# A change to a kernel

A Trainium2 kernel in raw Bass. Each change is traced through the code before it is run; then its result is given, and at the end why.

## The inputs

From the reference program:

~~~python
D_MODEL = 1024
BATCH = 1
SEQ = 256
DEPTH = 1
DEC_BATCH = 8
DEC_SEQ = 1
PAST_LEN = 1024
PAGE_SIZE = 128
H_A = 8
DH_A = 64
Q_BLOCK = 128
FORGET_BIAS = 7.0
H_B = 4
DK_B = 64
DV_B = 128
GLA_RANK = 16
GLA_TAU = 16.0
GLA_CHUNK = 64
N_EXPERTS = 32
TOP_K = 4
D_FF = 1024
SWIGLU_LIMIT = 7.0
SWIGLU_ALPHA = 1.702
MOE_BLOCK = 128
RMS_EPS = 1e-6
W_A = H_A * DH_A
WK_B = H_B * DK_B
WV_B = H_B * DV_B
IN_SIZES = (W_A, W_A, W_A, H_A, WK_B, WK_B, WV_B, WV_B, GLA_RANK, D_MODEL, D_MODEL)
D_IN = sum(IN_SIZES)
kernel_name = "fox_gla_parallel_moe_adaln_step"
_drawn_inputs = setup_inputs
def setup_inputs(seed: int = 0) -> dict:
    key = jax.random.key(seed)
    ks = jax.random.split(key, 40)
    n_pages = PAST_LEN // PAGE_SIZE
    n_phys = (DEC_BATCH * n_pages * 5) // 4
    f32 = jnp.float32
    def nrm(k, shape, scale):
        return jax.random.normal(k, shape, f32) * scale
    L = DEPTH
    d = D_MODEL
    inputs = {
        "x_prompt": nrm(ks[0], (BATCH, SEQ, d), 1.0),
        "x_sample": nrm(ks[1], (DEC_BATCH, DEC_SEQ, d), 1.0),
        "c_prompt": nrm(ks[2], (BATCH, d), 1.0),
        "c_sample": nrm(ks[3], (DEC_BATCH, d), 1.0),
        "cache_k": nrm(ks[4], (L, n_phys, PAGE_SIZE, H_A, DH_A), 1.0),
        "cache_v": nrm(ks[5], (L, n_phys, PAGE_SIZE, H_A, DH_A), 1.0),
        "cache_logf": jax.nn.log_sigmoid(FORGET_BIAS + nrm(ks[6], (L, n_phys, PAGE_SIZE, H_A), 1.0)),
        "state_gla": nrm(ks[7], (L, DEC_BATCH, H_B, DK_B, DV_B), 0.5),
        "page_table": jax.random.permutation(ks[8], n_phys)[:DEC_BATCH * n_pages]
                          .reshape(DEC_BATCH, n_pages).astype(jnp.int32),
        "g_mix": 1.0 + nrm(ks[9], (L, d), 0.01),
        "g_ffn": 1.0 + nrm(ks[10], (L, d), 0.01),
        "g_final": 1.0 + nrm(ks[11], (d,), 0.01),
        "w_ada": nrm(ks[12], (L, d, 6 * d), 0.5 * d ** -0.5),
        "b_ada": nrm(ks[13], (L, 6 * d), 0.01),
        "w_in": nrm(ks[14], (L, d, D_IN), d ** -0.5),
        "b_f": FORGET_BIAS + nrm(ks[15], (L, H_A), 0.5),
        "w_alpha": nrm(ks[16], (L, GLA_RANK, WK_B), GLA_RANK ** -0.5),
        "b_alpha": nrm(ks[17], (L, WK_B), 0.5),
        "g_gla": 1.0 + nrm(ks[18], (L, WV_B), 0.01),
        "w_branch": nrm(ks[19], (L, W_A + WV_B, d), W_A ** -0.5),
        "w_o": nrm(ks[20], (L, d, d), d ** -0.5),
        "w_router": nrm(ks[21], (L, d, N_EXPERTS), d ** -0.5),
        "b_router": nrm(ks[22], (L, N_EXPERTS), 0.01),
        "w_gu": nrm(ks[23], (L, N_EXPERTS, d, 2 * D_FF), d ** -0.5),
        "b_gu": nrm(ks[24], (L, N_EXPERTS, 2 * D_FF), 0.01),
        "w_d": nrm(ks[25], (L, N_EXPERTS, D_FF, d), D_FF ** -0.5),
        "b_d": nrm(ks[26], (L, N_EXPERTS, d), 0.01),
    }
    return inputs
def setup_inputs(seed=0):
    import zlib
    import numpy as np
    out = dict(_drawn_inputs(seed))
    spreads = {}
    factors = {'cache_k': 6.706,
     'cache_v': 5.467,
     'cache_logf': 200.0,
     'g_mix': 3.969,
     'g_ffn': 13.88,
     'g_final': 187.055,
     'g_gla': 30.05,
     'b_router': 24.821,
     'b_gu': 100.561,
     'b_d': 200.0}
    for name, (base, spread) in spreads.items():
        noise = np.random.default_rng([zlib.crc32(name.encode()), seed]).standard_normal(out[name].shape)
        drawn = base * np.exp(spread * noise) if base else spread * noise
        out[name] = __import__('jax').numpy.asarray(drawn.astype(out[name].dtype))
    for name, factor in factors.items():
        out[name] = (out[name] * factor).astype(out[name].dtype)
    return out
~~~

## The kernel

This version passes the check below. Parts that the changes do not touch are left out, as marked.

~~~python
from contextlib import ExitStack
import concourse.bass as bass
import numpy as np
from concourse import mybir
F32 = mybir.dt.float32
I32 = mybir.dt.int32
U32 = mybir.dt.uint32
ALU = mybir.AluOpType
ACT = mybir.ActivationFunctionType
AX_X = mybir.AxisListType.X
P = 128
D = 1024
KT = D // P
TP = 256
NS = 8
T = TP + NS
HA, DH = 8, 64
WA = HA * DH
HB, DK, DV = 4, 64, 128
CH = 64
NCH = TP // CH
PAGES, PAGE, N_PHYS = 8, 128, 80
NE, TOPK, FF = 32, 4, 1024
CAP = 64
PAIRS = NE // 2
MAX_ROUNDS = -(-T // CAP)
EPS = 1e-6
LIMIT, ALPHA = 7.0, 1.702
SCALE = DH ** -0.5
TAU = 16.0
NEG = -1e30
EXP_CLAMP = 80.0
QA, KA, VA, FA = 0, 512, 1024, 1536
QB, KB, VB = 1544, 1800, 2056
# ... lines 35 to 42 stand in the diff
SLOTS = 6
SLOT = 528 * KT
EXPERT_SLOTS = [(len(ITEMS) + s) % SLOTS for s in range(SLOTS)]
VEC_ROWS = {"b_ada": (0, 48), "g_mix": (48, 8), "g_ffn": (56, 8), "g_final": (64, 8), "g_gla": (72, 4),
            "b_alpha": (76, 2)}
N_VEC = 78
N_SMALL = 800
def decoder_step(nc, x_prompt, x_sample, c_prompt, c_sample, cache_k, cache_v, cache_logf, state_gla,
                 page_table, g_mix, g_ffn, g_final, w_ada, b_ada, w_in, b_f, w_alpha, b_alpha, g_gla,
                 w_branch, w_o, w_router, b_router, w_gu, b_gu, w_d, b_d,
                 y_prompt, y_sample, k_prompt, v_prompt, logf_prompt, gla_prompt,
                 k_sample, v_sample, logf_sample, gla_sample):
    with ExitStack() as ctx:
        def sb(name, shape, dt=F32):
            return ctx.enter_context(nc.sbuf_tensor(name, shape, dt))
        def sem(name):
            return ctx.enter_context(nc.semaphore(name))
        ps = ctx.enter_context(nc.psum_tensor("ps", [P, 8, 512], F32))
        ring = sb("ring", [P, SLOTS, SLOT])
        ident = sb("ident", [P, P])
        ones = sb("ones", [P, P])
        before = sb("before", [P, P])
        after = sb("after", [P, P])
        causal = sb("causal", [P, 2 * P])
        keep_s_le_t = sb("keep_s_le_t", [CH, CH])
        slots_iota = sb("slots_iota", [P, CAP])
        vecT = sb("vecT", [P, N_VEC])
        b_f_col = sb("b_f_col", [HA, 1])
        w_alpha_sb = sb("w_alpha_sb", [16, 256])
        pages_row = sb("pages_row", [1, NS * PAGES], I32)
        pages_col = sb("pages_col", [NS * PAGES, 1], I32)
        modT = sb("modT", [P, 48, 9])
        cT = sb("cT", [P, KT, 32])
        gain1 = sb("gain1", [P, KT, 9])
        gain2 = sb("gain2", [P, KT, 9])
        xT = sb("xT", [P, KT, T])
        hT = sb("hT", [P, KT, T])
        tok = sb("tok", [P, 3, D])
        zone = sb("zone", [P, 10560])
        k_tok = sb("k_tok", [P, 3, WA])
        v_tok = sb("v_tok", [P, 2, WA])
        oT = sb("oT", [P, 4, T])
        attn = sb("attn", [P, 4, 384])
        gla_S = sb("gla_S", [P, NCH, 2, DV])
        neg_cum = sb("neg_cum", [P, T])
        f_tok = sb("f_tok", [P, 5, HA])
        dec_scores = sb("dec_scores", [P, HA * NS, PAGES])
        small = sb("small", [P, N_SMALL])
        def part(base, rows, off, *dims):
            n = int(np.prod(dims))
            ap = base[rows, off:off + n]
# ... lines 94 to 98 left out
        ALLP = slice(0, P)
# ... lines 100 to 116 left out
        al_x = part(zone, ALLP, 6336, 2, T)
# ... lines 118 to 198 left out
        vstep, astep, gstep = sem("vstep"), sem("astep"), sem("gstep")
        named = {}
        def sig(name):
            if name not in named:
                named[name] = sem("s_" + name)
            return named[name]
# ... lines 205 to 238 left out
        def _(pe):
            def vector_bank():
                n = len(v_index)
                if n >= 3:
                    pe.wait_ge(vector_free, n - 2)
                return ps[:, 2 + n % 3, :]
# ... lines 245 to 247 left out
            def scalar_bank():
# ... lines 249 to 251 left out
                return ps[:, n % 2, :]
# ... lines 253 to 270 left out
            bank = vector_bank()
            vector_filled(transpose(bank[:, 0:N_VEC], vec_rows), "vectors")
            pe.wait_ge(sig("c_silu"), 1)
            bank = vector_bank()
# ... lines 275 to 278 left out
            for k in range(KT):
                bank = vector_bank()
# ... lines 281 to 283 left out
            def modulate(first, bank, n_parts):
                for n in n_parts:
                    item = f"ada{first + n}"
                    arrived(pe, item)
                    w = slot_ap(item)[:, 0:4096].rearrange("p (k c) -> p k c", k=2)
                    for kk in range(2):
                        for q in range(4):
                            ins = pe.matmul(bank[32 * q:32 * q + 32, :], cT[:, 2 * n + kk, :],
                                            w[:, kk, q * 512:(q + 1) * 512], start=(n == 0 and kk == 0),
                                            stop=(n == 3 and kk == 1), skip_group_check=True)
                    if n < 3:
                        release(ins, item)
                    elif first == 4:
                        ins.then_inc(sig("mod1_full"), 1)
                        freed[item] = (sig("mod1_full"), 1)
                    else:
                        vector_filled(ins, f"mod{first // 4}")
                        freed[item] = (vector_full, len(v_index))
            def turn_modulation(n):
# ... lines 303 to 306 left out
                bank = vector_bank()
# ... lines 308 to 312 left out
            bank = vector_bank()
# ... lines 314 to 317 left out
            modulate(0, vector_bank(), range(4))
            turn_modulation(0)
            def project(item, col, width, name, last=False, free=True):
# ... lines 321 to 323 left out
                bank = vector_bank() if to_vector else scalar_bank()
# ... lines 325 to 333 left out
            def query_rows(b):
                if b >= 2:
                    pe.wait_ge(query_free, b - 1)
                ins = pe.matmul(ps[:, 5 + b % 2, :], ident[0:NS, b:b + 1].to_broadcast([NS, P]), q_rows,
# ... lines 338 to 345 left out
            bank = vector_bank()
# ... lines 347 to 360 left out
            for name, src in (("k", kT), ("v", vT)):
                from_scalar(f"{name}3")
                for t, (t0, tn) in enumerate(TOK_TILES):
                    bank = vector_bank()
# ... lines 365 to 369 left out
            bank = vector_bank()
# ... lines 371 to 376 left out
            bank = vector_bank()
# ... lines 378 to 381 left out
            def head_scores(h):
                i, half = h // 2, slice(64 * (h % 2), 64 * (h % 2) + 64)
                bank = vector_bank()
# ... lines 385 to 399 left out
            def head_values(h):
                from_scalar(f"turned{h}")
                if h % 2 == 0:
                    pv_bank[0] = vector_bank()
# ... lines 404 to 434 left out
            for i in range(2):
                bank = vector_bank()
# ... lines 437 to 443 left out
            bank = vector_bank()
# ... lines 445 to 447 left out
            modulate(4, ps[:, 7, :], [0, 1])
            pe.wait_ge(sig("tri"), 5)
            pe.wait_ge(sig("qg_kg"), 2)
            for i in range(2):
                for f in range(2):
                    half = slice(64 * f, 64 * f + 64)
                    bank = vector_bank()
# ... lines 455 to 459 left out
            bank = vector_bank()
# ... lines 461 to 463 left out
            modulate(4, ps[:, 7, :], [2])
# ... lines 465 to 471 left out
            for i in range(2):
                for c2 in range(2):
                    bank = vector_bank()
# ... lines 475 to 478 left out
            modulate(4, ps[:, 7, :], [3])
            pe.wait_ge(sig("qe"), 1)
            from_vector("kv11")
            for h in range(HB):
                i, f = h // 2, h % 2
                bank = vector_bank()
                for c in range(NCH):
                    ins = pe.matmul(bank[:, c * CH:(c + 1) * CH], vb_tok[:, c, h * DV:(h + 1) * DV],
                                    A_T[:, i, f, c * CH:(c + 1) * CH], start=True, stop=(c == 0))
                    if c:
                        ins = pe.matmul(bank[:, c * CH:(c + 1) * CH], gla_S[:, c - 1, i, :],
                                        qe[:, f, i * NCH + c, :], start=False, stop=True)
                vector_filled(ins, f"ob{h}")
            from_vector("past_lf")
            pe.wait_ge(sig("tri"), 5)
            bank = vector_bank()
            vector_filled(pe.matmul(bank[:, :], ones[:, :], past_lf.rearrange("p a b -> p (a b)"),
                                    start=True, stop=True), "page_sums")
            bank = vector_bank()
            vector_filled(pe.matmul(bank[:, :], after[:, :], past_lf.rearrange("p a b -> p (a b)"),
                                    start=True, stop=True), "in_page_suffix")
            gate_tiles = [(item, m) for item in ("ga0", "ga1", "gb0", "gb1") for m in range(4)]
            def gate_tile():
                item, m = gate_tiles.pop(0)
                if m == 0:
                    arrived(pe, item)
                project(item, WIN[item][0] + m * P, P, f"{item}_{m}", last=(m == 3))
            gate_tile()
            turn_modulation(1)
            gate_tile()
            from_vector("vb_rows")
            for b in range(NS):
                if b in (3, 6):
                    gate_tile()
                bank = vector_bank()
                vector_filled(pe.matmul(bank[:, :], ident[0:NS, b:b + 1].to_broadcast([NS, P]), vb_rows,
                                        start=True, stop=True), f"v_row{b}")
            gate_tile()
            from_vector("v_row7")
            state = slot_ap("state")[:, 0:NS * 2 * DV].rearrange("p (b i v) -> p b i v", b=NS, i=2)
            bank = vector_bank()
            out = bank[:, 0:64].rearrange("p (i f b) -> p i f b", i=2, f=2, b=16)[:, :, :, 0:NS]
            for b in range(NS):
                for i in range(2):
                    ins = pe.matmul(out[:, i, :, b], state[:, b, i, :], qb_new[:, i, b, :],
                                    start=True, stop=True)
            vector_filled(ins, "ob_new")
            freed["state"] = (vector_full, len(v_index))
            gate_tile()
            pe.wait_ge(sig("ob_sq"), 1)
            for h in range(HB):
# ... lines 530 to 536 stand in the diff
            gate_tile()
# ... lines 538 to 544 stand in the diff
            vector_filled(pe.matmul(bank[:, :], ones[:, :], dec_scores[:, :, :].rearrange("p a b -> p (a b)"),
                                    start=True, stop=True), "dec_sums")
            pe.wait_ge(sig("values_cleared"), 1)
            def cached_values(b):
                arrived(pe, f"V{b}")
                pe.wait_ge(sig(f"second_half_V{b}"), 16 * (PAGES // 2))
                if b >= 2:
                    pe.wait_ge(sig("masked"), b - 1)
                v = slot_ap(f"V{b}")[:, 0:PAGES * WA].rearrange("p (j c) -> p j c", j=PAGES)
                for j in range(PAGES):
                    row = 32 * (j % 4)
                    ins = pe.matmul(ps[row:row + HA, 5 + b % 2, :], dec_scores[:, b:HA * NS:NS, j], v[:, j, :],
                                    start=(j < 4), stop=(j >= 4), skip_group_check=True)
                release(ins, f"V{b}")
            def sum_values(b):
                pe.wait_ge(sig("masked"), b + 1)
                pe.matmul(ps[0:NS, 7, :], to_row[:, b, :], masked[:, b % 2, :], start=(b == 0),
                          stop=(b == NS - 1)).then_inc(sig("values_summed"), 1)
            for b in range(NS):
# ... lines 564 to 580 stand in the diff
            wb = [slot_ap(f"wb{n}")[:, 0:4096].rearrange("p (k c) -> p k c", k=4) for n in range(2)]
            for m in range(KT):
                for n, src in enumerate((oT[:, :, :], obT)):
                    bank = vector_bank()
                    for k in range(4):
                        ins = pe.matmul(bank[:, 0:T], wb[n][:, k, m * P:(m + 1) * P], src[:, k, :],
                                        start=(k == 0), stop=(k == 3))
                    vector_filled(ins, f"y{n}_{m}")
                if m == 0:
                    turn_modulation(2)
            freed["wb0"] = freed["wb1"] = (vector_full, len(v_index))
            pe.wait_ge(sig("mixed"), 1)
            arrived(pe, "wo0")
            arrived(pe, "wo1")
            wo = [slot_ap(f"wo{n}")[:, 0:4096].rearrange("p (k c) -> p k c", k=4) for n in range(2)]
            for m in range(KT):
                bank = vector_bank()
                for k in range(KT):
                    ins = pe.matmul(bank[:, 0:T], wo[k // 4][:, k % 4, m * P:(m + 1) * P], hT[:, k, :],
                                    start=(k == 0), stop=(k == KT - 1))
                vector_filled(ins, f"out{m}")
            freed["wo0"] = freed["wo1"] = (vector_full, len(v_index))
            def sum_squares(name, ready):
                pe.wait_ge(sig(ready), 1)
                bank = vector_bank()
                for k in range(KT):
                    ins = pe.matmul(bank[:, 0:T], ones[:, :], sq_zone[:, k, :], start=(k == 0), stop=(k == KT - 1))
                vector_filled(ins, name)
            sum_squares("x1_ss", "x1_sq")
            pe.wait_ge(sig("h2T"), 1)
            pe.wait_ge(sig("w_r"), 16)
            bank = vector_bank()
            for t, (t0, tn) in enumerate(TOK_TILES):
                for k in range(KT):
                    ins = pe.matmul(bank[0:tn, t * NE:(t + 1) * NE], hT[:, k, t0:t0 + tn], w_r[:, k, :],
                                    start=(k == 0), stop=(k == KT - 1))
            vector_filled(ins, "logits")
            for t, (t0, tn) in enumerate(TOK_TILES):
                for g in range(2):
                    bank = scalar_bank()
                    for k in range(4):
                        ins = transpose(bank[0:tn, k * P:(k + 1) * P], hT[:, 4 * g + k, t0:t0 + tn])
                    scalar_filled(ins, f"h2_tok{t}{g}")
            pe.wait_ge(sig("chosen"), 3)
            bank = vector_bank()
            for t, (t0, tn) in enumerate(TOK_TILES):
                for u in range(t):
                    pe.matmul(bank[0:tn, t * NE:(t + 1) * NE], ones[:, 0:tn], chosen[:, u, :],
                              start=(u == 0), stop=False)
                pe.matmul(bank[0:tn, t * NE:(t + 1) * NE], before[0:tn, 0:tn], chosen[0:tn, t, :],
                          start=(t == 0), stop=True)
# ... lines 632 to 636 left out
            bank = vector_bank()
# ... lines 638 to 642 left out
            for m in range(KT):
                bank = vector_bank()
                vector_filled(pe.matmul(bank[:, 0:T], b_d_sb[:, m * P:(m + 1) * P], gatesT, start=True, stop=True),
                              f"bias{m}")
            def gather(n):
                pe.wait_ge(sig("pick_ready"), n + 1)
                for k in range(KT):
                    out = ps[:, 6 + k // 4, (k % 4) * P:(k % 4 + 1) * P]
# ... lines 651 to 659 left out
            def gate_up(n, j, edge, first, between):
# ... lines 661 to 663 left out
                banks = ps[:, 2 * j:2 * j + 2, :]
# ... lines 665 to 685 left out
            def turn_hidden(n, j, first):
# ... lines 687 to 689 left out
                for k in range(KT):
                    ins = pe.matmul(ps[:, 4, k * CAP:(k + 1) * CAP], hid[:, k * P:(k + 1) * P],
                                    ident[0:CAP, 0:CAP], start=True, stop=True)
                ins.then_inc(sig("turned"), 1)
            def turn_put(n):
                pe.wait_ge(sig("put_ready"), n + 1)
                pe.wait_ge(sig("turn_read"), 3 * n + 2)
                for t, (t0, tn) in enumerate(TOK_TILES):
                    ins = transpose(ps[:, 4, t0:t0 + tn], put[0:tn, t, :])
                ins.then_inc(sig("turned"), 1)
            def down(n, j, edge, first):
# ... lines 701 to 704 left out
                for s in range(2):
                    w = expert_slot("dn", s, e, edge)[:, 0:4096].rearrange("p (k c) -> p k c", k=4)
                    for kk in range(4):
                        k = 4 * s + kk
                        for half in range(2):
                            ins = pe.matmul(ps[64 * half:64 * half + CAP, 5, :], hidT[:, k, :],
# ... lines 711 to 713 left out
            def combine(n, ms):
                for m in ms:
# ... lines 716 to 719 left out
                    pe.matmul(ps[:, 6 + m % 2, 0:T], ye_tok[:, m * P:(m + 1) * P], putT,
# ... lines 721 to 774 left out
        def _(act):
# ... lines 776 to 789 left out
            def take(name):
                act.wait_ge(scalar_full, a_index[name])
                return ps[:, (a_index[name] - 1) % 2, :]
# ... lines 793 to 870 left out
            gate_names = [f"{item}_{m}" for item in ("ga0", "ga1", "gb0", "gb1") for m in range(4)]
            def take_gates(n):
                for _ in range(n):
# ... lines 874 to 897 left out
            def take_gathered(n):
                for g in range(2):
                    act.wait_ge(sig("gathered"), 2 * n + g + 1)
                    nc.scalar.activation(xg[:, 4 * g:4 * g + 4, :].rearrange("p a b -> p (a b)"),
                                         ps[:, 6 + g, :], ACT.Copy).then_inc(sig("xg_ready"), 1)
# ... lines 903 to 905 left out
            def take_hidden(n, j):
                act.wait_ge(sig("turned"), 3 * n + 1 + j)
                nc.scalar.activation(hidT, ps[:, 4, :].rearrange("p (k c) -> p k c", c=CAP), ACT.Copy)\
                    .then_inc(sig("turn_read"), 1)
            def take_put(n):
                act.wait_ge(sig("turned"), 3 * n + 3)
                nc.scalar.activation(putT, ps[:, 4, 0:T], ACT.Copy).then_inc(sig("turn_read"), 1)
            def take_output(n, j, last):
                act.wait_ge(sig("slots_used"), down_done(n, j, last))
                for half in range(2):
                    ins = nc.scalar.activation(ye_tok[64 * j:64 * j + CAP, half * 512:(half + 1) * 512],
                                               ps[64 * half:64 * half + CAP, 5, :], ACT.Copy)
# ... lines 918 to 956 left out
        def _(dve):
            steps = [0]
            def chain(ins):
                steps[0] += 1
                ins.then_inc(vstep, 1)
                dve.wait_ge(vstep, steps[0])
            def take(name):
                dve.wait_ge(vector_full, v_index[name])
                return ps[:, 2 + (v_index[name] - 1) % 3, :]
# ... lines 966 to 979 left out
            chain(V.memset(neg_cum[:, :], 0.0))
# ... lines 981 to 988 left out
            chain(V.reciprocal(rstd, rstd))
# ... lines 990 to 994 left out
            def modulation_rows(n):
                give(V.tensor_copy(mod_rows, take(f"mod{n}")), f"mod{n}")
# ... lines 997 to 1003 left out
            def normed(gain, shift, g, scale):
                V.scalar_tensor_tensor(out=gain[:, :, :], in0=modT[:, scale:scale + KT, :], scalar=1.0,
                                       in1=across(vec[g], 9), op0=ALU.add, op1=ALU.mult)
                chain(V.tensor_tensor(hT[:, :, :], xT[:, :, :], row_t.unsqueeze(1).to_broadcast([P, KT, T]),
# ... lines 1008 to 1011 left out
                chain(V.tensor_tensor(hT[:, :, TP:T], hT[:, :, TP:T], gain[:, :, 1:9], ALU.mult))
                return V.tensor_tensor(hT[:, :, TP:T], hT[:, :, TP:T], modT[:, shift:shift + KT, 1:9], ALU.add)
            give(V.tensor_copy(row_t, take("rstd")[:, 0:T]), "rstd", then_read=True)
            modulation_rows(0)
            modulation(0)
            normed(gain1, 0, "g_mix", KT).then_inc(sig("hT"), 1)
            def keys_half(b, part_no):
                if part_no == 0:
                    arrived(dve, f"K{b}")
                    dve.wait_ge(query_full, b + 1)
                n = PAGES // 2
                kc = slot_ap(f"K{b}")[:, part_no * n * WA:(part_no + 1) * n * WA]\
                    .rearrange("p (j c) -> p j c", c=WA)
                ins = V.tensor_tensor(kc, kc, ps[:, 5 + b % 2, :].unsqueeze(1).to_broadcast([P, n, WA]), ALU.mult)
                if part_no == 1:
                    ins.then_inc(query_free, 1)
                    dve.wait_ge(query_free, b + 1)
                else:
                    chain(ins)
                V.tensor_reduce(dec_scores[:, b:HA * NS:NS, part_no * n:(part_no + 1) * n]
                                .rearrange("p h j -> p j h"),
                                kc.rearrange("p j (h d) -> p j h d", d=DH), AX_X, ALU.add)\
                    .then_inc(keys_used, 1)
# ... lines 1035 to 1041 left out
            for b in range(2):
                for part_no in range(2):
                    keys_half(b, part_no)
# ... lines 1045 to 1054 left out
            dve.wait_ge(sig("f_log"), 1)
            chain(V.tensor_tensor(fT, fT, f_nabs, ALU.subtract))
            chain(V.tensor_tensor_scan(neg_cum[0:HA, 0:TP], ones[0:HA, 0:1].to_broadcast([HA, TP]), fT[:, 0:TP],
                                       0.0, ALU.mult, ALU.subtract))
            V.tensor_copy(neg_cum[64:64 + HA, 0:TP], neg_cum[0:HA, 0:TP])
            V.tensor_tensor(f_diag, across(ident[0:HA, 0:HA], NS),
                            fT[:, TP:T].unsqueeze(1).to_broadcast([HA, HA, NS]), ALU.mult)\
                .then_inc(sig("neg_cum"), 1)
            bank = take("f_tok")
            V.tensor_copy(f_tok[:, 0:2, :], bank[:, 0:2 * HA].rearrange("p (t h) -> p t h", h=HA))
            V.tensor_copy(f_tok[0:NS, 2, :], bank[0:NS, 2 * HA:3 * HA])
            give(V.tensor_copy(f_tok[:, 3:5, :], bank[:, 3 * HA:5 * HA].rearrange("p (t h) -> p t h", h=HA)),
                 "f_tok", then_read=True)
            bank = take("new")
            V.tensor_copy(s_new, bank[:, 0:64].rearrange("p (h b) -> p h b", b=NS))
            give(V.tensor_copy(f_new, bank[:, 64:128].rearrange("p (h b) -> p h b", b=NS)), "new")
            dve.wait_ge(sig("tri"), 5)
            def head_mask(h):
                bank = take(f"scores{h}")
                if h >= 2:
                    dve.wait_ge(scalar_full, a_index[f"turned{h - 2}"])
                sc = attn[:, h % 2, :]
                V.scalar_tensor_tensor(out=sc[:, 0:P], in0=bank[:, 0:P], scalar=f_tok[:, 3, h:h + 1],
                                       in1=causal[:, P:2 * P], op0=ALU.subtract, op1=ALU.add)
                give(V.scalar_tensor_tensor(out=sc[:, P:3 * P], in0=bank[:, P:3 * P], scalar=f_tok[:, 4, h:h + 1],
                                            in1=causal[:, :], op0=ALU.subtract, op1=ALU.add),
                     f"scores{h}", then_read=True)
                V.tensor_reduce(row_max[:, 2 * h:2 * h + 1], sc[:, 0:P], AX_X, ALU.max)
                chain(V.tensor_reduce(row_max[:, 2 * h + 1:2 * h + 2], sc[:, P:3 * P], AX_X, ALU.max))
                V.tensor_scalar(row_max[:, 2 * h:2 * h + 2], row_max[:, 2 * h:2 * h + 2], -1.0, None, ALU.mult)\
                    .then_inc(sig("neg_max"), 1)
            def head_norm(h):
                dve.wait_ge(sig("exps"), h + 1)
                sc = attn[:, h % 2, :]
                chain(V.reciprocal(row_inv[:, 2 * h:2 * h + 2], row_sum[:, 2 * h:2 * h + 2]))
                V.tensor_scalar(sc[:, 0:P], sc[:, 0:P], row_inv[:, 2 * h:2 * h + 1], None, ALU.mult)
                V.tensor_scalar(sc[:, P:3 * P], sc[:, P:3 * P], row_inv[:, 2 * h + 1:2 * h + 2], None,
                                ALU.mult).then_inc(sig("probs"), 1)
            for s in range(12):
                if s < HA:
                    head_mask(s)
                if s % 2 == 1 and 3 <= s < HA + 3:
                    i = (s - 3) // 2
                    give(V.tensor_copy(oT[:, i, 0:TP], take(f"o{i}")[:, 0:TP]), f"o{i}")
                if s < HA:
                    head_norm(s)
                if s < 10:
                    keys_half(2 + s // 2, s % 2)
            for i in range(2):
                give(V.tensor_scalar(al_x[:, i, :], take(f"alpha{i}")[:, 0:T], vec["b_alpha"][:, i:i + 1], None,
# ... lines 1105 to 1113 stand in the diff
            chain(V.tensor_scalar(e_q.rearrange("p (i c) t -> p i (c t)", i=2), al_x[:, :, 0:TP], 1.0 / TAU, None,
                                  ALU.mult))
            for ic in range(2 * NCH):
                ins = V.tensor_tensor_scan(al_b[:, ic, :], ones[:, 0:CH], e_q[:, ic, :], 0.0, ALU.mult, ALU.add)
            chain(ins)
# ... lines 1119 to 1128 stand in the diff
                return ap.rearrange("p (i c) t -> p i c t", i=2)
            dve.wait_ge(sig("al_exp"), 2)
            V.tensor_tensor(by_tile(e_q), by_tile(e_q), qb_p, ALU.mult).then_inc(sig("qg_kg"), 1)
            V.tensor_tensor(by_tile(e_k), by_tile(e_k), kb_p, ALU.mult).then_inc(sig("qg_kg"), 1)
            V.tensor_tensor(al_d, al_b[:, :, CH - 1:CH].to_broadcast([P, 2 * NCH, CH]), al_b, ALU.subtract)\
                .then_inc(sig("al_rest"), 1)
            chain(V.memset(qe, 0.0))
            dve.wait_ge(sig("al_exp"), 3)
            for f in range(2):
                half = slice(64 * f, 64 * f + 64)
                ins = V.tensor_tensor(qe[half, f, :, :].rearrange("p (i c) t -> p i c t", i=2),
                                      by_tile(e_b[half, :, :]), qb_p[half, :, :, :], ALU.mult)
            ins.then_inc(sig("qe"), 1)
            dve.wait_ge(sig("rest_exp"), 1)
            V.tensor_tensor(by_tile(al_d), by_tile(al_d), kb_p, ALU.mult).then_inc(sig("kd"), 1)
            chain(V.memset(A_T, 0.0))
            keep = keep_s_le_t[:, :].bitcast(U32).unsqueeze(1).to_broadcast([CH, NCH, CH])
            for i in range(2):
                for f in range(2):
# ... lines 1148 to 1153 stand in the diff
                for c2 in range(2):
                    bank = take(f"kv{i}{c2}")
                    for c in (2 * c2, 2 * c2 + 1):
                        for f in range(2):
                            half = slice(64 * f, 64 * f + 64)
                            kv = bank[half, (c % 2) * 256 + f * DV:(c % 2) * 256 + (f + 1) * DV]
                            if c == 0:
                                ins = V.tensor_copy(gla_S[half, 0, i, :], kv)
                            else:
                                ins = V.scalar_tensor_tensor(out=gla_S[half, c, i, :], in0=gla_S[half, c - 1, i, :],
                                                             scalar=e_b[half, i * NCH + c, CH - 1:CH], in1=kv,
                                                             op0=ALU.mult, op1=ALU.add)
                        if c % 2 == 0:
                            chain(ins)
                        elif (i, c2) == (1, 1):
# ... lines 1169 to 1174 stand in the diff
            dve.wait_ge(sig("mod1_full"), 1)
            V.tensor_copy(mod_rows, ps[:, 7, :]).then_inc(sig("mod1_rows"), 1)
            give(V.tensor_copy(past_suffix, take("page_sums")[:, :].rearrange("p (a j) -> p a j", j=PAGES)),
                 "page_sums", then_read=True)
            for j in range(PAGES - 2, 0, -1):
                chain(V.tensor_tensor(past_suffix[:, :, j:j + 1], past_suffix[:, :, j:j + 1],
                                      past_suffix[:, :, j + 1:j + 2], ALU.add))
            dve.wait_ge(keys_used, 2 * NS)
            ds_ = dec_scores[:, :, :]
            give(V.tensor_tensor(ds_, ds_, take("in_page_suffix")[:, :].rearrange("p (a j) -> p a j", j=PAGES),
                                 ALU.add), "in_page_suffix", then_read=True)
            chain(V.tensor_tensor(ds_[:, :, 0:PAGES - 1], ds_[:, :, 0:PAGES - 1], past_suffix[:, :, 1:PAGES], ALU.add))
            chain(V.tensor_tensor(ds_, ds_, f_new.rearrange("p h b -> p (h b)").unsqueeze(2)
                                  .to_broadcast([P, HA * NS, PAGES]), ALU.add))
            chain(V.tensor_reduce(dec_max, ds_, AX_X, ALU.max))
            V.tensor_tensor(dec_max, dec_max, s_new.rearrange("p h b -> p (h b)"), ALU.max)\
                .then_inc(sig("dec_max"), 1)
            modulation(1)
            state = slot_ap("state")[:, 0:NS * 2 * DV].rearrange("p (b i v) -> p b i v", b=NS, i=2)
            arrived(dve, "state")
            dve.wait_ge(sig("a_new"), 1)
            chain(V.tensor_tensor(state, state, la_new.rearrange("p i b -> p b i").unsqueeze(3)
                                  .to_broadcast([P, NS, 2, DV]), ALU.mult))
            for f in range(2):
                half = slice(64 * f, 64 * f + 64)
                ins = V.tensor_copy(qb_new[half, :, :, f], qbT[half, :, TP:T])
            for b in range(NS):
                bank = take(f"v_row{b}")
                for i in range(2):
                    for f in range(2):
                        half, h = slice(64 * f, 64 * f + 64), 2 * i + f
                        ins = V.scalar_tensor_tensor(out=state[half, b, i, :], in0=bank[half, h * DV:(h + 1) * DV],
                                                     scalar=kbT[half, i, TP + b:TP + b + 1],
                                                     in1=state[half, b, i, :], op0=ALU.mult, op1=ALU.add)
                give(ins, f"v_row{b}")
            bank = take("ob_new")
            give(V.tensor_copy(obT[:, :, TP:T], bank[:, 0:64].rearrange("p (h b) -> p h b", h=4)[:, :, 0:NS]),
                 "ob_new", then_read=True)
            V.tensor_tensor(ob_sq, obT, obT, ALU.mult).then_inc(sig("ob_sq"), 1)
            for h in range(HB):
                give(V.tensor_scalar(ob_rs[:, h, :], take(f"ob_ss{h}")[:, 0:T], 1.0 / DV, EPS, ALU.mult, ALU.add),
                     f"ob_ss{h}", then_read=(h == HB - 1))
            bank = take("dec_maxT")
            give(V.tensor_reduce(dec_m, bank[0:64, 0:P], AX_X, ALU.max), "dec_maxT", then_read=True)
            V.tensor_scalar(dec_diag, ident[0:64, 0:64], dec_m, None, ALU.mult).then_inc(sig("dec_diag"), 1)
            give(V.tensor_copy(dec_top, take("dec_top")[:, 0:64]), "dec_top", then_read=True)
            V.tensor_tensor(ds_, ds_, dec_top.unsqueeze(2).to_broadcast([P, HA * NS, PAGES]), ALU.subtract)
            V.tensor_tensor(s_new, s_new, dec_top.rearrange("p (h b) -> p h b", b=NS), ALU.subtract)\
                .then_inc(sig("dec_shift"), 1)
            dve.wait_ge(sig("ob_rms"), 1)
            chain(V.reciprocal(ob_rs, ob_rs))
            chain(V.tensor_tensor(obT, obT, ob_rs, ALU.mult))
            for h in range(HB):
                ins = V.scalar_tensor_tensor(out=obT[:, h, :], in0=obT[:, h, :], scalar=vec["g_gla"][:, h:h + 1],
                                             in1=rbT[:, h, :], op0=ALU.mult, op1=ALU.mult)
            ins.then_inc(sig("gla_done"), 1)
            bank = take("dec_sums")
            dve.wait_ge(sig("dec_probs"), 1)
            inv = dec_inv.rearrange("p h b -> p (h b)")
            give(V.tensor_reduce(inv, bank[:, :].rearrange("p (a j) -> p a j", j=PAGES), AX_X, ALU.add), "dec_sums",
                 then_read=True)
            chain(V.tensor_tensor(inv, inv, s_new.rearrange("p h b -> p (h b)"), ALU.add))
            chain(V.reciprocal(inv, inv))
            p_new = s_new.rearrange("p (i f) b -> p i f b", f=2)
            inv4 = dec_inv.rearrange("p (i f) b -> p i f b", f=2)
            for f in range(2):
                half = slice(64 * f, 64 * f + 64)
                ins = V.tensor_tensor(o_new[half, :, :], vT[half, :, TP:T], p_new[half, :, f, :], ALU.mult)
            chain(ins)
            for b in range(NS):
                dve.wait_ge(*freed[f"V{b}"])
                V.tensor_tensor(masked[:, b % 2, :].rearrange("p (h d) -> p h d", h=HA),
                                ps[:, 5 + b % 2, :].rearrange("p (h d) -> p h d", h=HA),
# ... lines 1248 to 1260 stand in the diff
                give(V.tensor_tensor(gbT[:, m, :], take(f"y1_{m}")[:, 0:T], gbT[:, m, :], ALU.mult), f"y1_{m}",
                     then_read=True)
                ins = V.tensor_tensor(hT[:, m, :], hT[:, m, :], gbT[:, m, :], ALU.add)
                if m == 0:
                    modulation(2)
            ins.then_inc(sig("mixed"), 1)
            def residual(m, branch, gate, done, sample_tmp):
                V.tensor_tensor(sample_tmp, branch[:, TP:T], modT[:, gate + m, 1:9], ALU.mult)
                done(V.scalar_tensor_tensor(out=xT[:, m, 0:TP], in0=branch[:, 0:TP], scalar=modT[:, gate + m, 0:1],
                                            in1=xT[:, m, 0:TP], op0=ALU.mult, op1=ALU.add))
                return V.tensor_tensor(xT[:, m, TP:T], xT[:, m, TP:T], sample_tmp, ALU.add)
            for m in range(KT):
                ins = residual(m, take(f"out{m}")[:, 0:T], 16,
                               lambda i, m=m: give(i, f"out{m}", then_read=True), o_new[:, m % 4, :])
            ins.then_inc(sig("x1"), 1)
            def rms_row(name, rms_ready):
                give(V.tensor_scalar(row_t, take(name)[:, 0:T], 1.0 / D, EPS, ALU.mult, ALU.add), name,
                     then_read=True)
                dve.wait_ge(sig(rms_ready), 1)
                chain(V.reciprocal(row_t, row_t))
            rms_row("x1_ss", "x1_rms")
            normed(gain2, 24, "g_ffn", 32).then_inc(sig("h2T"), 1)
            bank = take("logits")
            dve.wait_ge(sig("b_r"), 16)
            for t, (t0, tn) in enumerate(TOK_TILES):
                ins = V.tensor_tensor(logits[0:tn, t, :], bank[0:tn, t * NE:(t + 1) * NE], b_r[0:tn, :], ALU.add)
            give(ins, "logits", then_read=True)
            for t, (t0, tn) in enumerate(TOK_TILES):
                lg = logits[0:tn, t, :]
                chain(V.max(out=top8[0:tn, t, :], in_=lg))
                V.tensor_copy(keys8[0:tn, t, 0:4], top8[0:tn, t, 0:4])
                chain(V.tensor_copy(keys8[0:tn, t, 4:8], top8[0:tn, t, 0:1].to_broadcast([tn, 4])))
                chain(V.match_replace(out=rest[0:tn, t, :], in_to_replace=keys8[0:tn, t, :], in_values=lg,
                                      imm_value=NEG))
                V.tensor_tensor(chosen[0:tn, t, :], rest[0:tn, t, :], lg, ALU.not_equal)\
                    .then_inc(sig("chosen"), 1)
                V.tensor_scalar(keys8[0:tn, t, 7:8], top8[0:tn, t, 0:1], -1.0, None, ALU.mult)\
                    .then_inc(sig("top_neg"), 1)
            for t, (t0, tn) in enumerate(TOK_TILES):
                dve.wait_ge(sig("top_exp"), t + 1)
                g = gates[0:tn, t, :]
                chain(V.tensor_tensor(g, logits[0:tn, t, :], chosen[0:tn, t, :], ALU.mult))
                chain(V.tensor_reduce(rstd[0:tn, t:t + 1], g, AX_X, ALU.add))
                chain(V.reciprocal(rstd[0:tn, t:t + 1], rstd[0:tn, t:t + 1]))
                V.tensor_scalar(g, g, rstd[0:tn, t:t + 1], None, ALU.mult).then_inc(sig("gates"), 1)
            bank = take("places")
            chain(V.tensor_reduce(rounds_f[:, 0:1], bank[:, 3 * NE:4 * NE], AX_X, ALU.max))
            for t, (t0, tn) in enumerate(TOK_TILES):
                ins = V.scalar_tensor_tensor(out=place[0:tn, t, :], in0=bank[0:tn, t * NE:(t + 1) * NE], scalar=1.0,
                                             in1=chosen[0:tn, t, :], op0=ALU.add, op1=ALU.mult)
# ... lines 1311 to 1313 left out
            chain(ins)
# ... lines 1315 to 1317 left out
            chain(ins)
            chain(V.tensor_reduce(rounds_f[:, 1:2], thresholds, AX_X, ALU.add))
# ... lines 1320 to 1335 left out
            def swiglu(n, j, first):
                e = 2 * n + j
                dve.wait_ge(sig("slots_used"), gu_done(n, j, first))
                V.tensor_scalar(gate_v, ps[0:CAP, 2 * j:2 * j + 2, :].rearrange("p a b -> p (a b)"),
                                LIMIT, None, ALU.min).then_inc(sig("gate_ready"), 1)
                V.tensor_scalar(hid, ps[64:64 + CAP, 2 * j:2 * j + 2, :].rearrange("p a b -> p (a b)"),
# ... lines 1342 to 1348 left out
            def add_pair(n):
                for m in range(KT):
                    dve.wait_ge(sig("combined"), n * KT + m + 1)
                    V.tensor_tensor(acc[:, m, :], acc[:, m, :], ps[:, 6 + m % 2, 0:T], ALU.add)\
# ... lines 1353 to 1385 left out
            for m in range(KT):
                ins = residual(m, acc[:, m, :], 40, chain, o_new[:, m % 4, :])
            ins.then_inc(sig("x2"), 1)
            rms_row("x2_ss", "x2_rms")
            chain(V.tensor_tensor(hT[:, :, :], xT[:, :, :], row_t.unsqueeze(1).to_broadcast([P, KT, T]), ALU.mult))
# ... lines 1391 to 1394 left out
        def _(sp):
# ... lines 1396 to 1398 left out
            def load(item):
                n = ITEMS.index(item)
                if n >= SLOTS:
                    before_ = ITEMS[n - SLOTS]
                    sp.wait_ge(*freed[before_])
                    if before_ == "state":
                        sp.wait_ge(sig("state_stored"), 16)
                s, _ = landing[item]
# ... lines 1407 to 1426 left out
                elif item == "state":
# ... lines 1428 to 1456 left out
            def load_expert(kind, e, number, edge, phase_one=False):
                for s in range(4 if kind == "gu" else 2):
                    slot, _ = expert_landing(kind, s, 0, edge)
# ... lines 1460 to 1486 left out
        def _(pool):
# ... lines 1488 to 1520 left out
            nc.gpsimd.dma_start(gla_sample[0].rearrange("b (i f) k v -> (f k) (b i) v", f=2),
                                slot_ap("state")[:, 0:NS * 2 * DV].rearrange("p (a v) -> p a v", v=DV))\
# ... lines 1523 to 1552 left out
~~~

## The check

Each version is built for the chip and then run in the instruction-level simulator with its race detector on. The run must end, and the outputs must be finite and agree with the reference within bounds. A version can fail by a data race, a semaphore race, a deadlock, NaN or inf, wrong values, a read of memory that it has not written, or a refusal by the build. The simulator fills memory that was never written with NaN and refuses most reads of bytes that still belong to an earlier tile.

## Change 1, to the kernel above

~~~diff
--- before.py
+++ after.py
@@ -35,8 +35,8 @@
 RB, ALR, GA, GB = 2568, 3080, 3096, 4120
 TOK_TILES = [(0, 128), (128, 128), (256, 8)]
 ITEMS = (["ada0", "ada1", "ada2", "ada3", "qa", "ka", "va", "fqk", "K0", "K1", "vb", "K2", "K3", "rb"]
-         + ["K4", "K5", "K6", "K7", "ada4", "ada5", "ada6", "ada7", "state", "ga0", "ga1", "gb0", "V0", "V1",
-            "V2", "V3", "gb1", "V4", "V5", "V6", "V7", "ada8", "ada9", "ada10", "ada11"]
+         + ["K4", "K5", "K6", "K7", "ada4", "ada5", "ada6", "ada7", "state", "ga0", "ga1", "V0", "V1",
+            "gb0", "V2", "V3", "gb1", "V4", "V5", "V6", "V7", "ada8", "ada9", "ada10", "ada11"]
          + ["wb0", "wb1", "wo0", "wo1"])
 WIN = {"qa": (QA, 512), "ka": (KA, 512), "va": (VA, 512), "fqk": (FA, 520), "vb": (VB, 512),
        "rb": (RB, 528), "ga0": (GA, 512), "ga1": (GA + 512, 512), "gb0": (GB, 512), "gb1": (GB + 512, 512)}
@@ -530,7 +530,6 @@
                 bank = vector_bank()
                 vector_filled(pe.matmul(bank[:, 0:T], ones[:, :], ob_sq[:, h, :], start=True, stop=True),
                               f"ob_ss{h}")
-            gate_tile()
             pe.wait_ge(sig("dec_max"), 1)
             bank = vector_bank()
             vector_filled(transpose(bank[0:64, 0:P], dec_max), "dec_maxT")
@@ -538,7 +537,6 @@
             pe.wait_ge(sig("dec_diag"), 1)
             bank = vector_bank()
             vector_filled(pe.matmul(bank[:, 0:64], ones[0:64, :], dec_diag, start=True, stop=True), "dec_top")
-            gate_tile()
             gate_tile()
             pe.wait_ge(sig("dec_probs"), 1)
             bank = vector_bank()
@@ -564,17 +562,15 @@
                 cached_values(b)
                 if b:
                     sum_values(b - 1)
-                if b % 2 == 1:
+                for _ in range({1: 2, 2: 2, 3: 4}.get(b, 0)):
                     gate_tile()
-            gate_tile()
             sum_values(NS - 1)
-            gate_tile()
+            modulate(8, vector_bank(), range(4))
             pe.wait_ge(sig("o_rows"), 1)
             bank = vector_bank()
             for i in range(4):
                 ins = transpose(bank[:, i * NS:(i + 1) * NS], o_rows[:, i * P:(i + 1) * P])
             vector_filled(ins, "o_past")
-            modulate(8, vector_bank(), range(4))
             arrived(pe, "wb0")
             arrived(pe, "wb1")
             pe.wait_ge(sig("oT"), 1)
@@ -1105,9 +1101,8 @@
                                      ALU.add), f"alpha{i}", then_read=True)
             V.scalar_tensor_tensor(out=al_nabs, in0=al_x, scalar=-1.0, in1=al_x, op0=ALU.mult, op1=ALU.min)\
                 .then_inc(sig("al_nabs"), 1)
-            V.tensor_scalar(al_x, al_x, 0.0, None, ALU.min)
+            chain(V.tensor_scalar(al_x, al_x, 0.0, None, ALU.min))
             give(V.tensor_copy(vb_rows, take("vb_rows")[0:NS, :]), "vb_rows")
-            keys_half(NS - 1, 0)
             dve.wait_ge(sig("al_log"), 1)
             chain(V.tensor_tensor(al_x, al_x, al_nabs, ALU.subtract))
             V.tensor_scalar(la_new, al_x[:, :, TP:T], 1.0 / TAU, None, ALU.mult).then_inc(sig("la_new"), 1)
@@ -1119,10 +1114,6 @@
             chain(V.tensor_tensor(al_d, al_b, al_b[:, :, CH // 2 - 1:CH // 2].to_broadcast([P, 2 * NCH, CH]),
                                   ALU.subtract))
             V.tensor_scalar(al_d, al_d, EXP_CLAMP, -EXP_CLAMP, ALU.min, ALU.max).then_inc(sig("al_d"), 1)
-            keys_half(NS - 1, 1)
-            for b in range(2):
-                ins = V.memset(ps[:, 5 + b, :], 0.0)
-            ins.then_inc(sig("values_cleared"), 1)
             qb_p = qbT[:, :, 0:TP].rearrange("p i (c t) -> p i c t", t=CH)
             kb_p = kbT[:, :, 0:TP].rearrange("p i (c t) -> p i c t", t=CH)
             def by_tile(ap):
@@ -1148,6 +1139,7 @@
                     bank = take(f"A{i}{f}")
                     give(V.copy_predicated(A_T[:, i, f, :].rearrange("p (c t) -> p c t", t=CH), keep,
                                            bank[0:CH, 0:TP].rearrange("p (c t) -> p c t", t=CH)), f"A{i}{f}")
+            keys_half(NS - 1, 0)
             give(V.tensor_copy(past_lf, take("past_lf")[:, :].rearrange("p (a j) -> p a j", j=PAGES)), "past_lf",
                  then_read=True)
             for i in range(2):
@@ -1169,6 +1161,10 @@
                             give(ins, f"kv{i}{c2}")
                         else:
                             give(ins, f"kv{i}{c2}", then_read=True)
+            keys_half(NS - 1, 1)
+            for b in range(2):
+                ins = V.memset(ps[:, 5 + b, :], 0.0)
+            ins.then_inc(sig("values_cleared"), 1)
             dve.wait_ge(sig("stored_early"), 16 * 6)
             for h in range(HB):
                 give(V.tensor_copy(obT[:, h, 0:TP], take(f"ob{h}")[:, 0:TP]), f"ob{h}")
@@ -1248,13 +1244,13 @@
                                 across(head_of_row, DH), ALU.mult).then_inc(sig("masked"), 1)
             dve.wait_ge(sig("values_summed"), NS)
             V.tensor_copy(o_rows, ps[0:NS, 7, :]).then_inc(sig("o_rows"), 1)
+            modulation_rows(2)
             o_past = take("o_past")[:, 0:4 * NS].rearrange("p (i b) -> p i b", b=NS)
             give(V.tensor_tensor(o_new, o_new, o_past, ALU.add), "o_past", then_read=True)
             for f in range(2):
                 half = slice(64 * f, 64 * f + 64)
                 ins = V.tensor_tensor(oT[half, :, TP:T], o_new[half, :, :], inv4[half, :, f, :], ALU.mult)
             ins.then_inc(sig("oT"), 1)
-            modulation_rows(2)
             dve.wait_ge(scalar_free, a_index["gb1_3"])
             for m in range(KT):
                 give(V.tensor_tensor(hT[:, m, :], take(f"y0_{m}")[:, 0:T], gaT[:, m, :], ALU.mult), f"y0_{m}")
~~~

### Trace

1. The hunks in order.
 - `ITEMS`: gb0 moves from index 25 to 27; V0 and V1 become 25 and 26. The length stays 43, so `EXPERT_SLOTS` is unchanged.
 - PE: one `gate_tile()` goes after the `ob_ss` loop and one after `dec_top`.
 - PE value loop: gate tiles become 2, 2, 4 at b = 1, 2, 3; the two later ones go. `modulate(8, ...)` moves ahead of the `o_rows` wait.
 - DVE: the `al_x` clip gets `chain`; `keys_half(7, 0)` moves after the A_T copies; `keys_half(7, 1)` and the two bank memsets move after `kv11`.
 - DVE: `modulation_rows(2)` moves ahead of the `o_past` take.

2. Does the tile list still empty exactly? `gate_tiles` has 16 entries. Before the value loop: one, one after `turn_modulation(1)`, two at b = 3 and 6 of the v_rows, one after them, one after `ob_new`, one after `dec_maxT`, one after `dec_top`: 8, exactly ga0 and ga1. The loop adds 2 + 2 + 4 = 8. The sum is 16, with gb1_3 last, so `a_index["gb1_3"]` still names the last gate.

3. Can the ring wait on itself? Item n waits for n-6.
 - ga0 (23) waits for K7 (17), V0 for ada5, V1 for ada6, gb0 (27) for ada7, whose `freed` is `mod1_full`.
 - V2 (28) waits for state (22), as before; V3 for ga0, released at tile 3; gb1 (30) for ga1, released at tile 7, before the value loop.
 - V4 waits for V0, V5 for V1, V6 (33) for gb0, released at b = 2, V7 for V2.
 - ada8 to ada11 wait for V3, gb1, V4, V5; wb0 and wb1 for V6 and V7; wo0 and wo1 for ada8 and ada9.
 Every release precedes the use on PE. The second-half issuers' code is left out.

4. Does the late K7 block anything? PE reaches ga0 only after `in_page_suffix`. DVE reaches `keys_half(7, 1)` after `kv11`, and nothing PE needs up to `kv11` comes from ga0. ada4 to ada7 need K3's successors up to K5 only, and state needs K6. `keys_used` still reaches 16 before `dve.wait_ge(keys_used, 2 * NS)`.

5. Are banks 5 and 6 safe? Query 7 is in bank 6. Inside `keys_half(7, 1)` the multiply increments `query_free`, and DVE waits for 8 before the reduce, so the PSUM read has finished before the memset. Bank 5 was last read for b = 6. `modulate(4)` uses bank 7 and `vector_bank` banks 2 to 4. `cached_values` follows `pe.wait_ge(sig("values_cleared"), 1)`. No collision.

6. Which DVE dependencies lost their spacer? The Trainium skill's VectorE page says DRAIN does not make a same-engine read-after-write safe. The clip of `al_x` used to have the chain inside `keys_half` behind it; its own `chain` now covers the subtract. For `al_d`, the clip signals ACT, and DVE waits for `al_exp` >= 2 before rewriting it; the exponents needed the clip. The reduce into `dec_scores` is covered by `keys_used`.

7. Does the modulation swap keep the bank order? PE fills dec_sums, mod2, o_past; DVE takes them in that order. `modulate(8)` does not need `o_rows`; DVE signals `o_rows` before waiting for mod2. No cycle. `freed["ada11"]` takes `len(v_index)` right after mod2's fill, so its count is right. Could the early `mod_rows` write land on `o_rows`, which PE then transposes? The layout lines are left out; nothing printed shows an overlap. The earlier reader of `mod_rows` is finished, since `modulation(1)` took its result.

8. Can the ACT order deadlock? ACT is unchanged, and its `take_gates` calls around the `dec_probs` exponent are left out. PE now supplies 8 gates, not 10, before waiting for `dec_probs`. In the old order tile 9 reused the bank of tile 7, so ACT had to take at least 8 before PE could reach its wait for `dec_probs`. A count of 8 fits the new order; 9 or 10 would stop both engines. Tile 6 after `dec_maxT` needs `dec_max`, which DVE makes without ACT's gates. At b = 3 four tiles need ACT to drain two banks, which it can do after `dec_probs`.

9. Does the value sum still hold? `sum_values(7)` waits for `masked` >= 8; DVE's masking waits on `freed[V7]` and not on gates. `o_rows` follows `values_summed` = 8.

10. The printed lines close most of the orders examined. The riskiest point is the gate count before `dec_probs`: printed lines do not bound ACT's demand at 8 from above. The riskiest new access is the bank 5 and 6 memset, closed by the `query_free` wait. The forecast is a pass, with a deadlock through ACT as the main remaining risk and a `mod_rows` overlap next.

Verdict before the run: it passes the check (chance of passing: 69 in 100).

### Result

The version passed the check.

## Why change 1 passed

A near version failed with a data race:

~~~text
RaceCondition: Single-core race (core 0)
READ(zone) without proper synchronization with prior op WRITE(zone) which is DVE instruction #160, but this READ is only synchronized with DVE instructions through #159.
Prior Instruction I-3649 : DVE TensorScalarPtr out=[dt.float32@zone_set+6336:[[10560, 128], [1, 528]]] in=[dt.float32@zone_set+6336:[[10560, 128], [1, 528]], 0] op0=AluOpType.min reverse0=False op1=AluOpType.bypass reverse1=False apply_transpose=False is_tensor_scalar_addr=False is_scalar_tensor_tensor=False is_tensor_tensor_scan=False negate_second_output=False 
[cut]
~~~

From that version to this one:

~~~diff
--- before.py
+++ after.py
@@ -1102,5 +1102,5 @@
             V.scalar_tensor_tensor(out=al_nabs, in0=al_x, scalar=-1.0, in1=al_x, op0=ALU.mult, op1=ALU.min)\
                 .then_inc(sig("al_nabs"), 1)
-            V.tensor_scalar(al_x, al_x, 0.0, None, ALU.min)
+            chain(V.tensor_scalar(al_x, al_x, 0.0, None, ALU.min))
             give(V.tensor_copy(vb_rows, take("vb_rows")[0:NS, :]), "vb_rows")
             dve.wait_ge(sig("al_log"), 1)
~~~

The weak point is the removal of `keys_half(NS - 1, 0)` after the clip of `al_x`. Its `chain(ins)` made DVE wait on `vstep` for a later instruction of its own before `chain(V.tensor_tensor(al_x, al_x, al_nabs, ALU.subtract))` read the clipped values. The passing version gives the clip its own `chain`.

The near version lacks only that. Its message names the unprotected write, I-3649, a min whose input and output sit at zone offset 6336 with 528 columns. That is `al_x`, declared at 6336 with shape 2 by T. It is DVE instruction #160, and the read was synchronized only through #159. The message as printed cuts off the reader; likely it is that subtract. The `al_log` wait does not cover the clip, because ACT was signalled from `al_nabs`, issued earlier.

The deciding rule is in the message: a read needs synchronization with the earlier write. The Trainium skill's VectorE page adds that DRAIN does not protect a read on the same engine, though it also reports that one intervening DVE op removed the measured stale read. The `vb_rows` copy intervenes here, so nothing here shows that the near version would be wrong on a chip.

Elsewhere, the wait for `query_free` of 8 precedes the memsets, and 8 plus 8 calls still empty `gate_tiles`.

The trace in hindsight. Step 6 decided it: it matched the removed `keys_half` chain to the clip's new one. Step 4 is false in "need K3's successors up to K5 only": `ada4` waits for K3 itself, and the four predecessors are K3, rb, K4 and K5. Its conclusion stands, since none of them is K7. The gate counts of 8 and 8 and the other slot predecessors recount correctly. Step 8 rested on the left-out ACT lines and step 7 on the left-out layout of `mod_rows` and `o_rows`; the pass settles, for the simulator, that neither stopped or raced this run.

To carry over. When a block is moved away from between a DVE write and a later DVE read, check whether a semaphore wait inside it ordered that pair, and whether the new code puts a wait on the write itself.
